# A change to a kernel

A Trainium2 kernel in raw Bass. Each change is traced through the code before it is run; then its result is given, and at the end why.

## The inputs

From the reference program:

~~~python
D_MODEL = 1024
BATCH = 1
SEQ = 256
DEPTH = 2
CHUNK = 64
MEM_LEN = 256
EPS = 1e-6
ROPE_THETA = 10000.0
MIX_WIDTH = D_MODEL // 2
A_HEAD_DIM = 64
A_HEADS = MIX_WIDTH // A_HEAD_DIM
A_KV_HEADS = A_HEADS // 4
A_WINDOW = 128
A_WIN_CHUNKS = A_WINDOW // CHUNK
B_BLOCK = 128
B_GROUPS = 4
B_GROUP_DIM = MIX_WIDTH // B_GROUPS
C_GROUPS = 8
C_CONV = 3
N_BRANCH = 3
X_HEADS = 4
X_HEAD_DIM = D_MODEL // X_HEADS
N_GROUPS = 4
EXPERTS_PER_GROUP = 8
N_EXPERTS = N_GROUPS * EXPERTS_PER_GROUP
TOP_K = 2
EXPERT_FF = D_MODEL // 2
MOE_BLOCK = 128
IN_WIDTHS = (A_HEADS * A_HEAD_DIM, A_KV_HEADS * A_HEAD_DIM, A_KV_HEADS * A_HEAD_DIM,
             MIX_WIDTH, MIX_WIDTH, MIX_WIDTH, MIX_WIDTH, MIX_WIDTH, N_BRANCH * D_MODEL)
IN_TOTAL = (A_HEADS + 2 * A_KV_HEADS) * A_HEAD_DIM + 5 * MIX_WIDTH + N_BRANCH * D_MODEL
kernel_name = 'hybrid_chunk_causal_swa_gmlp_shortconv_hmoe'
_drawn_inputs = setup_inputs
def setup_inputs(seed: int = 0) -> dict:
    key = jax.random.key(seed)
    ks = jax.random.split(key, 27)
    L, D = DEPTH, D_MODEL
    def nrm(k, shape, scale):
        return jax.random.normal(k, shape, jnp.float32) * scale
    return {
        'x': nrm(ks[0], (BATCH, SEQ, D), 1.0),
        'mem': nrm(ks[1], (BATCH, MEM_LEN, D), 1.0),
        'positions': jnp.broadcast_to(jnp.arange(SEQ, dtype=jnp.int32), (BATCH, SEQ)),
        'mix_norm': 1.0 + nrm(ks[2], (L, D), 0.05),
        'w_in': nrm(ks[3], (L, D, IN_TOTAL), D ** -0.5),
        'b_gate': nrm(ks[4], (L, N_BRANCH * D), 0.1),
        'attn_sinks': nrm(ks[5], (L, A_HEADS), 0.5),
        'gmlp_ln_g': 1.0 + nrm(ks[6], (L, MIX_WIDTH), 0.05),
        'gmlp_ln_b': nrm(ks[7], (L, MIX_WIDTH), 0.02),
        'gmlp_w_s': nrm(ks[8], (L, B_GROUPS, B_BLOCK, B_BLOCK), B_BLOCK ** -0.5),
        'gmlp_b_s': 1.0 + nrm(ks[9], (L, B_GROUPS, B_BLOCK), 0.1),
        'conv_w': nrm(ks[10], (L, C_CONV, MIX_WIDTH), C_CONV ** -0.5),
        'w_branch': nrm(ks[11], (L, N_BRANCH, MIX_WIDTH, D), MIX_WIDTH ** -0.5),
        'w_out': nrm(ks[12], (L, D, D), D ** -0.5),
        'xattn_norm': 1.0 + nrm(ks[13], (L, D), 0.05),
        'mem_norm': 1.0 + nrm(ks[14], (L, D), 0.05),
        'w_xq': nrm(ks[15], (L, D, D), D ** -0.5),
        'w_xkv': nrm(ks[16], (L, D, 2 * D), D ** -0.5),
        'w_xo': nrm(ks[17], (L, D, D), D ** -0.5),
        'ffn_norm': 1.0 + nrm(ks[18], (L, D), 0.05),
        'w_router_group': nrm(ks[19], (L, D, N_GROUPS), D ** -0.5),
        'b_router_group': nrm(ks[20], (L, N_GROUPS), 0.01),
        'w_router_expert': nrm(ks[21], (L, D, N_EXPERTS), D ** -0.5),
        'b_router_expert': nrm(ks[22], (L, N_EXPERTS), 0.01),
        'w_expert_in': nrm(ks[23], (L, N_EXPERTS, D, 2 * EXPERT_FF), D ** -0.5),
        'w_expert_out': nrm(ks[24], (L, N_EXPERTS, EXPERT_FF, D), EXPERT_FF ** -0.5),
        'final_norm': 1.0 + nrm(ks[25], (D,), 0.05),
    }
def setup_inputs(seed=0):
    import zlib
    import numpy as np
    out = dict(_drawn_inputs(seed))
    spreads = {}
    factors = {'attn_sinks': 8.0,
     'xattn_norm': 3.108,
     'mem_norm': 3.115,
     'b_router_expert': 2.929,
     'b_router_group': 3.493}
    for name, (base, spread) in spreads.items():
        noise = np.random.default_rng([zlib.crc32(name.encode()), seed]).standard_normal(out[name].shape)
        drawn = base * np.exp(spread * noise) if base else spread * noise
        out[name] = __import__('jax').numpy.asarray(drawn.astype(out[name].dtype))
    for name, factor in factors.items():
        out[name] = (out[name] * factor).astype(out[name].dtype)
    return out
~~~

## The kernel

This version passes the check below. Parts that the changes do not touch are left out, as marked.

~~~python
from contextlib import ExitStack
import numpy as np
import concourse.bass as bass
from concourse import mybir
F32 = mybir.dt.float32
F32R = mybir.dt.float32r
I32 = mybir.dt.int32
ALU = mybir.AluOpType
ACT = mybir.ActivationFunctionType
AX = mybir.AxisListType
P = 128
D = 1024
T = 256
L = 2
KC = D // P
TB = T // P
# ... lines 17 to 26 left out
UNIT = 4096
SPARE = (3, 3)
EI = 8
TURNS = NE // EI
ROW_MIX, ROW_GATE, ROW_CONV, ROW_XN, ROW_MN, ROW_FF, ROW_FIN = 0, 8, 32, 44, 52, 60, 68
ROWS = 76
C_ID, C_TRI, C_ROT, C_SWAP, C_RSW, C_INV, C_IOTA, C_IDX, C_THR, C_END = 0, 128, 256, 384, 512, 640, 641, 897, 898, 905
KV_UNITS = ["xk0", "xk1", "xv0", "xv1"]
# ... lines 35 to 37 left out
def plan_units():
    number, first_expert, pieces, at = {}, [], [], 0
    for layer in range(L):
# ... lines 41 to 57 left out
KV_JOBS = [("xk", 4), ("xv", 4)]
KV_LOAD_BEHIND = (15, 36, 54, 72)
KV_CAST_IN = (7, 13, 19, 25)
KV_PIECE_IN = (8, 9, 14, 15, 20, 21, 26, 27)
# ... lines 62 to 68 stand in the diff
        order += jobs(layer + 1, KV_JOBS) if layer + 1 < L else []
    order += jobs(L, [("norm0", 1), ("out", 4)])
    bank_of = {"xo": (0, 1, 4, 0), "htok": (5, 7, 2, 3), "router": 6, "moe": None, "place": 4, "start": 6, "table": 6}
    plan, used, at, held = {}, [0] * 8, 0, 0
    for key in order:
        early = key[0] > 0 and key[1] in ("xk", "xv")
        bank = 6 if early else bank_of.get(key[1], at % 8)
# ... lines 76 to 85 left out
        at = bank + 1
# ... lines 87 to 105 left out
def trunk(nc, A, out):
    with ExitStack() as ctx:
        def sb(name, shape, dt=F32):
# ... lines 109 to 111 left out
        def placed(name, shape, dt=F32):
            at = -(-nc.sbuf_base // 32) * 32
# ... lines 114 to 119 left out
        hT, hT_at = placed("hT", [P, KC, T])
# ... lines 121 to 123 left out
        psum = ctx.enter_context(nc.psum_tensor("banks", [P, 8, 512], F32))
        cst = sb("cst", [P, C_END])
        ones = sb("ones", [P, P])
        cosT = sb("cosT", [P, T])
        sinT = sb("sinT", [P, T])
        vec = sb("vec", [P, L, ROWS])
        sinks = sb("sinks", [P, L, 8])
        rbias = sb("rbias", [P, L, NG + NE])
        bs = sb("bs", [1, 512])
        stat = sb("stat", [P, 512])
        small = sb("small", [P, 96])
# ... lines 135 to 140 stand in the diff
        wsT = sb("wsT", [P, 4, P])
        tabi = sb("tabi", [1, 2 * 16 + 1], I32)
        zero = sb("zero", [P, P])
        mhat_dram = nc.dram_tensor("mhat", (P, KC * T), F32).ap()
        kv_dram = nc.dram_tensor("kv", (L, 2, P, KC * T), F32).ap()
        ident = cst[:, C_ID:C_ID + P]
# ... lines 147 to 172 left out
        next_mhat = over("next_mhat", whi_at, 2 * (UNIT // 2), KC, T, dt=F32)
        next_hi = over("next_hi", hT_at, 0, KC, T)
        next_lo = over("next_lo", whi_at, 2 * (UNIT // 2), KC, T)
        spare_lo = over("spare_lo", spare_at, 0, UNIT)
        m_lo = over("m_lo", arena_at, 2048, KC, T)
        m_hi = over("m_hi", arena_at, 4480, KC, T)
        k_made = region(6528, KC, T)
        v_made = region(0, TB, D)
        mem_raw = region(6528, TB, D)
        x_raw = region(8576, TB, D)
# ... lines 183 to 188 stand in the diff
        cb = region(1024, MC, T)
        merged = region(0, KC, T)
        merged_lo = over("merged_lo", arena_at, 0, KC, T)
        vtok = region(2048, 3, P)
        uT = region(2432, MC, T)
        yb_lo = over("yb_lo", arena_at, 2432, MC, T)
        vg = region(3456, TB, MW)
# ... lines 196 to 239 left out
            return r if r < R else r + SPARE[layer]
        bank_free = [sem(f"bank_free{i}") for i in range(8)]
        S = {n: sem(n) for n in (
            "acc_ready", "units_used", "act_step", "dve_step", "pool_step", "x_loaded", "mem_loaded", "cst_loaded", "small_loaded", "rows_loaded",
# ... lines 244 to 251 stand in the diff
        def moe_sems(tag):
            return {n: sem(f"{n}_{tag}") for n in (
                "sel_ready", "sel_used", "swt_turned", "swt_ready", "gathered", "xe_ready", "gu_ready", "silu_ready",
                "hid_ready", "hidT_ready", "y_done", "y_copied")}
        main_sems = moe_sems("main")
        extra_sems = [dict(moe_sems(f"extra{i}"), loaded=sem(f"extra_loaded{i}"), used=sem(f"extra_used{i}")) for i in range(L)]
# ... lines 258 to 273 left out
        def job_begin(pe, layer, name, i=0):
            bank, _, before = JOB[layer, name, i]
            if before:
                pe.wait_ge(bank_free[bank], before)
            return psum[:, bank, :]
        def job_wait(eng, layer, name, i=0):
            bank, ready, _ = JOB[layer, name, i]
            eng.wait_ge(S["acc_ready"], ready)
            return psum[:, bank, :]
        def free(layer, name, i=0):
            return bank_free[JOB[layer, name, i][0]]
        block = ctx.enter_context(nc.Block())
        @block.sync
        def _(sp):
# ... lines 288 to 303 left out
            def slot_is_free(u):
# ... lines 305 to 310 left out
                if before:
                    layer, name = before[0]
                    sp.wait_ge(S["acc_ready"], piece_job(layer, name, 0 if name == "kv" else 1)[1])
                else:
                    layer = max(i for i in range(L) if FIRST_EXPERT[i] <= u - R)
                    sp.wait_ge(S["units_used"], 3 * NE * layer + unit_at(layer, u - R - FIRST_EXPERT[layer]) + 1)
            def load_dense(layer, name):
                u = UNIT_NO[layer, name]
                src = source(layer, name)
                slot_is_free(u)
# ... lines 321 to 333 stand in the diff
                    load_dense(layer, name)
                    if name == "xq0":
                        w1 = A["w_expert_in"][layer].rearrange("e (h p k) n -> e h p (k n)", h=2, p=P)
                        if layer:
                            sp.wait_ge(S["acc_ready"], piece_job(layer, KV_UNITS[-1], 1)[1])
                        sp.dma_start(spare_units[0], w1[R // 3, R % 3]).then_inc(spare_loaded[0], 16)
                u0 = FIRST_EXPERT[layer]
                w1 = A["w_expert_in"][layer].rearrange("e (h p k) n -> e h p (k n)", h=2, p=P)
                w2 = A["w_expert_out"][layer].rearrange("e (p k) n -> e p (k n)", p=P)
                def expert_unit(place, e, x, loaded):
                    src = w1[bass.ds(e, 1), x] if x < 2 else w2[bass.ds(e, 1)]
                    sp.dma_start(place, src.squeeze(0)).then_inc(loaded, 16)
# ... lines 346 to 352 left out
                for n in range(R):
                    ring_unit(n)
                    if n == R - 1 and SPARE[layer] > 1:
                        sp.wait_ge(S["acc_ready"], piece_job(layer, "xo1", 1)[1])
                        spare_load(1)
                        sp.wait_ge(S["ssq_ready"], 4 * (layer + 1))
# ... lines 359 to 362 left out
                def next_kv_load(j):
                    name = KV_UNITS[j]
                    if j:
                        sp.wait_ge(S["acc_ready"], piece_job(layer + 1, KV_UNITS[j - 1], 1)[1])
                    else:
                        sp.wait_ge(S["mhat_stored"], 16)
                        sp.dma_start(next_mhat.rearrange("p a b -> p (a b)"), mhat_dram).then_inc(S["mhat_loaded"], 16)
                    sp.dma_start(spare_unit[:, :].rearrange("p (k n) -> p k n", k=KC), source(layer + 1, name)).then_inc(S["next_kv_loaded"], 16)
# ... lines 371 to 375 left out
                else:
                    with sp.Fori(0, TURNS - 1) as turn:
                        for n in range(head + R, head + R + 3 * EI):
                            _, slot = expert_place(layer, n)
                            sp.wait_ge(S["units_used"], turn * (3 * EI) + (3 * NE * layer + n - R + 1))
# ... lines 381 to 387 left out
                sp.sem_inc(X["used"], 1)
                sp.wait_ge(S["table_ready"], layer + 1)
                count = sp.value_load(tabi[0:1, 32:33], min_val=0, max_val=XB)
                with sp.If(count > 0):
                    with sp.Fori(0, count) as k:
                        e = sp.value_load(tabi[0:1, bass.ds(k, 1)], min_val=0, max_val=NE - 1)
                        sp.wait_ge(X["used"], k + 1)
# ... lines 395 to 398 left out
                sp.wait_ge(X["used"], count + 1)
                for x in range(3) if layer + 1 < L else []:
                    sp.sem_inc(slot_loaded[(u1 + x) % R], 16)
            for i in range(4):
                sp.wait_ge(S["out_ready"], i + 1)
                sp.dma_start(out[0].rearrange("(t p) d -> t p d", p=P)[i % 2, :, (i // 2) * 512:(i // 2) * 512 + 512],
                             arena[:, i * 512:(i + 1) * 512]).then_inc(S["stored"], 16)
            sp.wait_ge(S["stored"], 64)
        @block.gpsimd
        def _(pool):
            pool.memset(ones[:, :], 1.0).then_inc(S["pool_step"], 1)
        @block.scalar
        def _(act):
            steps = [0]
            def link(ins):
                steps[0] += 1
                ins.then_inc(S["act_step"], 1)
                act.wait_ge(S["act_step"], steps[0])
            def post(ins, stage):
                link(ins)
                act.sem_inc(S[stage], 1)
            split = [0]
            def split_to(layer, unit, half, ahead=2):
                while split[0] <= ahead_of(layer, unit, half, ahead):
                    n = split[0]
                    key = PIECES[n]
                    early = lambda piece: piece[0] > 0 and piece[1] in KV_UNITS
                    if early(key):
                        j = KV_UNITS.index(key[1])
                        act.wait_ge(S["next_kv_loaded"], 16 * (j + 1))
                        if j == 0:
                            act.wait_ge(S["units_used"], 3 * NE * (key[0] - 1) + R + 3)
                        else:
                            act.wait_ge(S["acc_ready"], piece_job(*PIECES[n - 2])[1])
                    else:
                        u = UNIT_NO[key[:2]]
                        act.wait_ge(slot_loaded[u % R], 16 * (u // R + 1))
                        if n >= HI:
                            before = PIECES[n - HI]
                            act.wait_ge(S["acc_ready"], piece_job(*((before[0], KV_UNITS[-1], 1) if early(before) else before))[1])
# ... lines 439 to 444 stand in the diff
            act.dma_start(rbias[:, :, NG:], A["b_router_expert"].unsqueeze(0).broadcast_to([P, L, NE])).then_inc(S["small_loaded"], 16)
            two = lambda acc: acc.rearrange("p (c t) -> p c t", c=2)
            def evac(layer, name, i, dst, signal, func=None, view=two):
                src = view(job_wait(act, layer, name, i))
                post(act.copy(dst, src) if func is None else act.activation(dst, src, func), signal)
                act.sem_inc(free(layer, name, i), 1)
            def root(no, layer, name):
# ... lines 452 to 458 stand in the diff
                    post(act.activation(hT[:, 2 * (j % 2):2 * (j % 2) + 2, :], two(acc), ACT.Square, accum_out=ssq[:, j:j + 1]), "ssq_ready")
                act.wait_ge(S["ssq_biased"], layer + 1)
                for tb in range(TB):
                    post(act.activation(rms_tok[:, tb:tb + 1], ssq[:, 2 + tb:3 + tb], ACT.Sqrt, bias=ssq_bias[:, tb:tb + 1],
                                        scale=1.0 / D), "rms_ready")
                n_x[0] += 1
            def x_squares():
                for i in range(4):
                    act.wait_ge(S["x_ready"], 4 * n_x[0] + i + 1)
                    post(act.activation(hT[:, 2 * i:2 * i + 2, :], xT[:, 2 * i:2 * i + 2, :], ACT.Square), "sq_ready")
                n_x[0] += 1
            def x_root(layer, name):
                root(n_norm[0], layer, name)
                n_norm[0] += 1
            def x_high():
                for i in range(4):
                    act.wait_ge(S["h_full"], 4 * (n_norm[0] - 1) + i + 1)
                    post(act.copy(h_hi[:, 2 * i:2 * i + 2, :], hT[:, 2 * i:2 * i + 2, :]), "h_high")
            def x_norm(layer, name, split_high):
                x_squares()
                x_root(layer, name)
                if split_high:
# ... lines 481 to 519 stand in the diff
            for layer in range(L):
                if layer:
                    split_to(layer, "q", 0)
                    x_norm(layer, "norm0", True)
                    act.wait_ge(S["stage_stored0"], 64)
                    act.wait_ge(S["stage_stored1"], 64)
                act.dma_start(wsr[:, :, :], A["gmlp_w_s"][layer].rearrange("g i j -> i g j")).then_inc(S["ws_loaded"], 16)
                act.dma_start(lnt[:, 0, :], A["gmlp_ln_g"][layer:layer + 1].broadcast_to([P, MW])).then_inc(S["ln_loaded"], 16)
                act.dma_start(lnt[:, 1, :], A["gmlp_ln_b"][layer:layer + 1].broadcast_to([P, MW])).then_inc(S["ln_loaded"], 16)
                act.dma_start(bs[0:1, :], A["gmlp_b_s"][layer].rearrange("g i -> (g i)").unsqueeze(0)).then_inc(S["ln_loaded"], 16)
                for l in range(L) if layer == 0 else ():
                    act.dma_start(gff[:, l, :].rearrange("p (h k) -> p h k", h=2),
                                  A["ffn_norm"][l].rearrange("(h p k) -> p h k", h=2, p=P)).then_inc(S["gff_loaded"], 16)
                act.dma_start(wr[:, :, 0:NG], A["w_router_group"][layer].rearrange("(k p) n -> p k n", p=P)).then_inc(S["wr_loaded"], 16)
                act.dma_start(wr[:, :, NG:], A["w_router_expert"][layer].rearrange("(k p) n -> p k n", p=P)).then_inc(S["wr_loaded"], 16)
# ... lines 535 to 569 left out
                for i in range(2):
                    acc = job_wait(act, layer, "pv", i)
# ... lines 572 to 580 left out
                for h in range(2):
                    for i in range(3):
                        for j in range(2):
                            split_to(layer, f"gate{i}{h}", j)
                            acc = job_wait(act, layer, f"gate{i}{h}", j)
                            if n >= 2:
                                act.wait_ge(S["sig_used"], n - 1)
                            for c in range(2):
                                col = ROW_GATE + i * KC + h * 4 + j * 2 + c
                                link(act.activation(sig[:, j, c * T:(c + 1) * T], acc[:, c * T:(c + 1) * T], ACT.Sigmoid,
                                                    bias=vec[:, layer, col:col + 1]))
                            act.sem_inc(free(layer, f"gate{i}{h}", j), 1)
                            act.sem_inc(S["sig_ready"], 1)
# ... lines 594 to 597 left out
                for i in range(4):
# ... lines 599 to 601 left out
                    act.wait_ge(S["merged_full"], 4 * layer + i + 1)
                    post(act.copy(h_hi[:, 2 * i:2 * i + 2, :], merged[:, 2 * i:2 * i + 2, :]), "merged_high")
                act.wait_ge(S["acc_ready"], JOB[layer, "br21", 1][1])
                act.wait_ge(S["merged_high"], 4 * layer + 4)
                act.wait_ge(S["merged_ready"], 4 * layer + 4)
                act.wait_ge(S[("k_stored", "stage_stored0")[layer]], (16, 64)[layer])
                act.wait_ge(S[("v_stored", "stage_stored1")[layer]], (16, 64)[layer])
                act.dma_start(kxT.rearrange("p a b -> p (a b)"), kv_dram[layer, 0]).then_inc(S["kv_loaded"], 16)
                act.dma_start(vx.rearrange("p a b -> p (a b)"), kv_dram[layer, 1]).then_inc(S["kv_loaded"], 16)
# ... lines 611 to 616 left out
                def turned(i):
                    hp, tb = i // 2, i % 2
                    acc = job_wait(act, layer, "xpt", i)
# ... lines 620 to 622 left out
                    act.sem_inc(free(layer, "xpt", i), 1)
                    act.sem_inc(S["xprobT_ready"], 1)
# ... lines 625 to 637 left out
                for i in range(4):
# ... lines 639 to 641 left out
                    acc = job_wait(act, layer, "xpv", i)
# ... lines 643 to 648 left out
                for j in range(4):
                    half, tb = j // 2, j % 2
                    acc = job_wait(act, layer, "htok", j)
                    post(act.activation(htok_hi[:, tb, half * 512:half * 512 + 512].rearrange("t (k p) -> t k p", k=4),
                                        acc.rearrange("t (p k) -> t k p", k=4), ACT.Copy, scale=rstd_tok[:, tb:tb + 1]), "htok_high")
                def router_exps():
                    act.wait_ge(S["r_shift"], layer + 1)
                    link(act.activation(rt[:, 20, 0:8], rt[:, 20, 0:8], ACT.Exp))
                    post(act.activation(rt[:, 21, 0:2], rt[:, 21, 0:2], ACT.Exp), "r_exp")
                    link(act.activation(small[:, 58:59], small[:, 95:96], ACT.Silu))
                router_exps()
                def next_kv(n):
# ... lines 661 to 667 stand in the diff
                        i = KV_PIECE_IN.index(n)
                        kind, i = i // 4, i % 4
                        stage = lnt[:, i % 2, :]
                        stored = S[f"stage_stored{i % 2}"]
                        if kind or i >= 2:
                            act.wait_ge(stored, 16 * (2 * kind + i // 2))
                        evac(layer + 1, ("xk", "xv")[kind], i, two(stage), "kv_made")
                        if kind == 0:
                            act.dma_start(kv_dram[layer + 1, 0][:, i * 512:(i + 1) * 512], stage).then_inc(stored, 16)
                        else:
                            act.dma_start(kv_dram[layer + 1, 1].rearrange("p (t d) -> p t d", t=TB)[:, :, i * 256:(i + 1) * 256],
                                          two(stage)).then_inc(stored, 16)
                act.wait_ge(S["gff_loaded"], 32)
                def experts(Q, turn, ne, after=lambda e: None):
                    n0 = turn * ne
                    for k in range(KC):
                        act.wait_ge(Q["gathered"], turn * 4 + (k // 2 + 1))
                        act.activation(xTe[:, k, 0:ne * SL], psum[:, (7, 5)[k // 2 % 2], k % 2 * T:k % 2 * T + ne * SL], ACT.Copy,
                                       scale=gff[:, layer, k:k + 1]).then_inc(Q["xe_ready"], 1)
                    for e in range(ne):
# ... lines 688 to 690 left out
                        act.copy(swt[:, e, :], psum[:, 7, 0:T]).then_inc(Q["swt_ready"], 1)
# ... lines 692 to 709 left out
        def _(dve):
            steps = [0]
            def link(ins):
                steps[0] += 1
                ins.then_inc(S["dve_step"], 1)
                dve.wait_ge(S["dve_step"], steps[0])
            def post(ins, stage):
                link(ins)
                dve.sem_inc(S[stage], 1)
            split = [0]
            def split_to(layer, unit, half, ahead=2):
                while split[0] <= ahead_of(layer, unit, half, ahead):
                    key = PIECES[split[0]]
                    dve.wait_ge(S["w_high"], split[0] + 1)
                    post(dve.tensor_tensor(piece_view(w_lo, *key), piece_view(ring, *key), high_view(*key).bitcast(F32),
                                           ALU.subtract), "w_split")
                    split[0] += 1
            def bc(v, n):
                return v.unsqueeze(2).broadcast_to([P, v.shape[1], n])
            two = lambda acc: acc.rearrange("p (c t) -> p c t", c=2)
            flat = lambda v: v.rearrange("p a b -> p (a b)")
            post(dve.memset(zero[:, :], 0.0), "zero_ready")
            post(dve.memset(small[:, 95:96], EPS), "eps_ready")
            n_norm, n_high, n_x, n_sum = [0], [0], [4], [0]
            def pair_sums(*pairs):
                for i in pairs:
# ... lines 736 to 742 stand in the diff
                link(dve.reciprocal(rstd, std))
                for i in range(5):
                    for k in (2 * i, 2 * i + 1) if i < 4 else ():
                        ins = dve.scalar_tensor_tensor(hT[:, k, :], xT[:, k, :], vec[:, layer, col + k:col + k + 1], rstd,
                                                       ALU.mult, ALU.mult)
                        if k % 2:
                            post(ins, "h_full")
                    if split_low and i:
                        n_high[0] += 1
                        dve.wait_ge(S["h_high"], n_high[0])
                        part = slice(2 * i - 2, 2 * i)
# ... lines 754 to 778 stand in the diff
                link(dve.tensor_copy(ang, posrow[:, :]))
                link(dve.tensor_scalar(ang, ang, inv, None, ALU.mult))
                C1, C2 = 6.28125, 0.0019350051879882812
                C3 = 2 * np.pi - C1 - C2
                for dst, ahead in ((sinT[:, :], 0.0), (cosT[:, :], 0.25)):
                    link(dve.tensor_scalar(turns_f, ang, 1.0 / (2 * np.pi), ahead, ALU.mult, ALU.add))
# ... lines 785 to 796 left out
            def add_x(layer, name, i):
                acc = job_wait(dve, layer, name, i)
                dst = xT[:, 2 * i:2 * i + 2, :]
                post(dve.tensor_tensor(dst, dst, two(acc), ALU.add), "x_ready")
                dve.sem_inc(free(layer, name, i), 1)
# ... lines 802 to 808 stand in the diff
                if layer == 0:
                    dve.wait_ge(S["k_stored"], 16)
                    dve.wait_ge(S["v_stored"], 16)
                link(dve.memset(kbd[:, :, :, :], 0.0))
# ... lines 813 to 815 left out
                cos2 = cosT[:, :].unsqueeze(1).broadcast_to([P, 2, T])
# ... lines 817 to 819 left out
                for i in range(3):
                    acc = two(job_wait(dve, layer, "rot", i))
                    link(dve.tensor_tensor(tmp, acc, sin2, ALU.mult))
                    dve.sem_inc(free(layer, "rot", i), 1)
# ... lines 824 to 828 left out
                    else:
                        swapped = job_wait(dve, layer, "rot", 3)
                        link(dve.tensor_tensor(kraw[:, 0, :], kraw[:, 0, :], cosT[:, :], ALU.mult))
                        link(dve.tensor_tensor(kraw[:, 1, :], swapped[:, 0:T], cosT[:, :], ALU.mult))
                        dve.sem_inc(free(layer, "rot", 3), 1)
# ... lines 834 to 837 left out
                    dve.sem_inc(S["qk_ready"], 1)
# ... lines 839 to 842 left out
                for i in range(4):
                    g, p = i // 2, i % 2
                    acc = job_wait(dve, layer, "s", i).rearrange("p (h k) -> p h k", h=4)
# ... lines 846 to 852 left out
                    dve.sem_inc(free(layer, "s", i), 1)
                    dve.sem_inc(S["s_shifted"], 1)
# ... lines 855 to 878 left out
                job_wait(dve, layer, "pt", 3)
# ... lines 880 to 913 left out
                def merged_part(i):
                    dve.wait_ge(S["merged_high"], 4 * layer + i + 1)
                    part = slice(2 * i, 2 * i + 2)
# ... lines 917 to 940 left out
                            dve.sem_inc(S["sig_used"], 1)
                            if i == 2:
                                dve.sem_inc(S["merged_full"], 1)
# ... lines 944 to 954 left out
                def shift(i):
# ... lines 956 to 961 left out
                    dve.sem_inc(free(layer, "xs", i), 1)
                    dve.sem_inc(S["xs_shifted"], 1)
                def scale(i):
# ... lines 965 to 969 left out
                def o_part(i):
                    dve.wait_ge(S["o_high"], 4 * layer + i + 1)
                    acc = job_wait(dve, layer, "xpv", i)
                    part = slice(2 * i, 2 * i + 2)
                    post(dve.tensor_tensor(o_lo[:, part, :], two(acc), h_hi[:, part, :].bitcast(F32), ALU.subtract), "o_ready")
                    dve.sem_inc(free(layer, "xpv", i), 1)
# ... lines 976 to 997 left out
                acc = job_wait(dve, layer, "router")
# ... lines 999 to 1001 left out
                dve.sem_inc(free(layer, "router"), 1)
# ... lines 1003 to 1024 left out
                def token_low(j):
                    half, tb = j // 2, j % 2
                    part = lambda v: v[:, tb, half * 512:half * 512 + 512].rearrange("t (k p) -> t k p", k=4)
                    dve.wait_ge(S["htok_high"], 4 * layer + j + 1)
                    acc = job_wait(dve, layer, "htok", j)
                    post(dve.scalar_tensor_tensor(part(htok_lo), acc.rearrange("t (p k) -> t k p", k=4), rstd_tok[:, tb:tb + 1],
                                                  part(htok_hi).bitcast(F32), ALU.mult, ALU.subtract), "htok_ready")
                    dve.sem_inc(free(layer, "htok", j), 1)
                token_low(0)
# ... lines 1034 to 1040 stand in the diff
                pl = acc[:, 0:TB * NE].rearrange("p (t n) -> p t n", t=TB)
                dve.wait_ge(S["mask_ready"], layer + 1)
                link(dve.scalar_tensor_tensor(place[:, :, :], pl, 1.0, mask[:, :, :], ALU.add, ALU.mult))
                link(dve.tensor_scalar(place[:, :, :], place[:, :, :], -1.0, None, ALU.add))
                link(dve.tensor_scalar(tab[0:NE, 0:7], thr[0:NE], acc[0:NE, 64:65], None, ALU.is_lt))
                dve.sem_inc(free(layer, "place"), 1)
# ... lines 1047 to 1075 left out
                def main_turn(turn, before=lambda: None, between=lambda: None, after=lambda e: None):
                    def build():
                        Q = main_sems
                        io = iota[:, 0:SL].unsqueeze(1).broadcast_to([P, EI, SL])
                        at = (turn - base) * EI
# ... lines 1081 to 1092 left out
                def extra_blocks():
                    link(dve.tensor_reduce(tab[0:NE, 8:9], tab[0:NE, 0:7], AX.X, ALU.add))
                    dve.sem_inc(S["extra_ready"], 1)
                def spans():
                    acc = job_wait(dve, layer, "start")
                    link(dve.tensor_copy(tab[0:NE, 9:10], acc[0:NE, T:T + 1]))
                    dve.sem_inc(free(layer, "start"), 1)
# ... lines 1100 to 1107 left out
                    dve.sem_inc(S["span_ready"], 1)
                def table():
                    acc = job_wait(dve, layer, "table")
                    link(dve.tensor_copy(tabi[0:1, 0:33], acc[0:1, T:T + 33]))
                    dve.sem_inc(free(layer, "table"), 1)
                    dve.sem_inc(S["table_ready"], 1)
# ... lines 1114 to 1126 left out
                with dve.If(count > 0):
                    with dve.Fori(0, count) as k:
                        e = dve.value_load(tabi[0:1, bass.ds(k, 1)], min_val=0, max_val=NE - 1)
                        b = dve.value_load(tabi[0:1, bass.ds(k + 16, 1)], min_val=0, max_val=7)
                        def build():
                            Q = extra_sems[layer]
# ... lines 1133 to 1152 left out
        def _(pe):
            def done(ins):
                ins.then_inc(S["acc_ready"], 1)
            def turn_in(name, src, loaded):
                pe.wait_ge(S[loaded], 16)
                for i in range(4):
                    acc = job_begin(pe, 0, name, i)
                    for c in range(2):
                        for tb in range(TB):
                            d = (2 * i + c) * P
                            ins = pe.transpose(acc[:, c * T + tb * P:c * T + (tb + 1) * P], src[:, tb, d:d + P], ident)
                    done(ins)
            n_norm = [0]
            def norm(layer, name):
                acc = job_begin(pe, layer, name)
                for i in range(4):
                    pe.wait_ge(S["sum_ready"], 4 * n_norm[0] + i + 1)
                    ins = pe.matmul(acc[:, 0:T], ones[:, :], hT[:, 2 * i, :], start=i == 0, stop=i == 3)
                done(ins)
                n_norm[0] += 1
# ... lines 1173 to 1176 left out
            def three(acc, w, x, kc, stationary, moving, waits=None):
                for k in range(kc):
                    if waits and k % 2 == 0:
                        waits(k // 2)
# ... lines 1181 to 1185 left out
            def dense(layer, unit, job, x, kc=KC, i0=0, waits=None, halves=(0, 1)):
                for half in halves:
                    w = piece(layer, unit, half)
                    acc = job_begin(pe, layer, job, i0 + half)
                    for c in range(2):
                        ins = three(acc[:, c * T:(c + 1) * T], w, x, kc, lambda a, k: w[a][:, k, c * P:(c + 1) * P],
                                    lambda b, k: x[b][:, k, :], waits if half == 0 and c == 0 else None)
                    done(ins)
            def dense_by_parts(layer, unit, job, x, waits, i0=0):
                w, acc = {}, {}
                for part, half in ((0, 0), (1, 0), (0, 1), (1, 1), (2, 0), (2, 1), (3, 0), (3, 1)):
                    if half == 0:
                        waits(part)
# ... lines 1199 to 1209 left out
            def dense_tokens(layer, unit, job, x, i0=0, halves=(0, 1)):
                for half in halves:
                    w = piece(layer, unit, half)
                    acc = job_begin(pe, layer, job, i0 + half)
                    for tb in range(TB):
                        ins = three(acc[:, tb * T:(tb + 1) * T], w, x, KC, lambda a, k: x[a][:, k, tb * P:(tb + 1) * P],
                                    lambda b, k: w[b][:, k, :])
                    done(ins)
            h, m, o = (h_hi, h_lo), (m_hi, m_lo), (h_hi, o_lo)
            n_h = [0]
            def h_part(i):
                pe.wait_ge(S["h_ready"], 4 * n_h[0] + i + 1)
# ... lines 1222 to 1238 stand in the diff
                if layer:
                    norm(layer, "norm0")
                dense_by_parts(layer, "q", "q", h, h_part)
                n_h[0] += 1
                w = piece(layer, "kv", 0)
                acc = job_begin(pe, layer, "k")
                done(three(acc[:, 0:T], w, h, KC, lambda a, k: w[a][:, k, 0:P], lambda b, k: h[b][:, k, :]))
                acc = job_begin(pe, layer, "v")
# ... lines 1247 to 1267 left out
                for i in range(4):
                    g, p = i // 2, i % 2
                    acc = job_begin(pe, layer, "s", i).rearrange("p (h k) -> p h k", h=4)
                    for half in range(2):
                        c = 2 * p + half
                        for hp in range(2):
                            q = qT[:, 2 * g + hp, c * 64:(c + 1) * 64]
                            rows = slice(half * 64, half * 64 + 64)
# ... lines 1276 to 1570 left out
def kernel(**inputs):
# ... lines 1572 to 1580 left out
    aps["cst"] = nc.dram_tensor("in_cst", (P, C_END), F32, kind="ExternalInput").ap()
# ... lines 1582 to 1585 left out
~~~

## The check

Each version is built for the chip and then run in the instruction-level simulator with its race detector on. The run must end, and the outputs must be finite and agree with the reference within bounds. A version can fail by a data race, a semaphore race, a deadlock, NaN or inf, wrong values, a read of memory that it has not written, or a refusal by the build. The simulator fills memory that was never written with NaN and refuses most reads of bytes that still belong to an earlier tile.

## Change 1, to the kernel above

~~~diff
--- before.py
+++ after.py
@@ -62,7 +62,7 @@
 def plan_jobs():
     def jobs(layer, table):
         return [(layer, row[0], i + (row[2] if len(row) > 2 else 0)) for row in table for i in range(row[1])]
-    order = jobs(0, [("mem", 4), ("vec", 2), ("memnorm", 1), ("x", 4), ("xk", 2), ("norm0", 1), ("xk", 2, 2), ("xv", 4)])
+    order = jobs(0, [("vec", 2), ("mem", 4), ("xk", 2), ("memnorm", 1), ("x", 4), ("xk", 2, 2), ("norm0", 1), ("xv", 4)])
     for layer in range(L):
         order += jobs(layer, ([("norm0", 1)] if layer else []) + MIX_JOBS)
         order += jobs(layer, [("moe", 4), ("place", 1), ("start", 1), ("table", 1)])
@@ -135,6 +135,8 @@
         ssq, ssq_bias, rms_tok, rstd_tok = small[:, 48:52], small[:, 52:54], small[:, 54:56], small[:, 56:58]
         rstd = stat[:, 0:T]
         std = stat[:, T:2 * T]
+        mem_diag = stat[:, T:2 * T]
+        mem_ssq, mem_rms, mem_rstd_tok = small[:, 60:62], small[:, 62:64], small[:, 64:66]
         wr = sb("wr", [P, KC, NG + NE])
         gff = sb("gff", [P, L, KC])
         lnt = sb("lnt", [P, 2, MW])
@@ -183,6 +185,7 @@
         vecrows = region(4096, L, P)[0:ROWS]
         mem_T = region(0, KC, T)
         posrow = lnt[:, 0, 0:T].bitcast(I32)
+        mem_rstd = lnt[:, 1, T:2 * T]
         qT = region(0, MC, T)
         kbd = region(1024, 2, 2, T)
         cx = region(0, MC, T)
@@ -244,8 +247,8 @@
             "ws_loaded", "ln_loaded", "wr_loaded", "x_ready", "mem_ready", "sq_ready", "sum_ready", "std_ready", "h_full", "h_high", "h_ready",
             "vec_ready", "angles", "rope_ready", "qraw_ready", "qk_ready", "v_ready", "gelu_ready", "ln_std", "ln_var", "vn_ready",
             "ws_ready", "ws_masked", "s_shifted", "s_exped", "prob_ready", "probT_ready", "c_ready", "y_full", "y_high", "y_ready",
-            "sig_ready", "sig_used", "merged_full", "merged_high", "merged_ready", "kv_made", "k_stored", "v_stored", "kv_loaded",
-            "mhat_ready", "mhat_stored", "mhat_loaded", "m_high", "m_ready", "next_kv_loaded", "stage_stored0", "stage_stored1",
+            "sig_ready", "sig_used", "merged_full", "merged_high", "merged_ready", "kv_made", "k_made", "k_stored", "v_stored", "kv_loaded",
+            "mem_squared", "mem_rooted", "mem_diag_ready", "mem_rstd_ready", "mhat_ready", "mhat_stored", "mhat_loaded", "m_high", "m_ready", "next_kv_loaded", "stage_stored0", "stage_stored1",
             "qx_ready", "xs_shifted", "xs_exped", "xprob_ready", "xprobT_ready", "o_high", "o_ready", "htok_high", "htok_ready", "gff_loaded", "wr_scaled", "ssq_ready", "ssq_biased", "rms_ready", "rstd_ready", "r_shift",
             "r_exp", "mask_ready", "extra_ready", "span_ready", "table_ready", "out_ready", "stored", "zero_ready", "eps_ready",
             "w_high", "w_split")}
@@ -321,13 +324,9 @@
                 _, kc, n = src.shape
                 sp.dma_start(ring[:, u % R, 0:kc * n].rearrange("p (k n) -> p k n", k=kc), src).then_inc(slot_loaded[u % R], 16)
             sp.dma_start(mem_raw, A["mem"][0].rearrange("(t p) d -> p t d", p=P)).then_inc(S["mem_loaded"], 16)
+            load_dense(0, KV_UNITS[0])
             sp.dma_start(x_raw, A["x"][0].rearrange("(t p) d -> p t d", p=P)).then_inc(S["x_loaded"], 16)
-            for src, at in ((A["mix_norm"], ROW_MIX), (A["b_gate"], ROW_GATE), (A["conv_w"].rearrange("l k n -> l (k n)"), ROW_CONV),
-                            (A["xattn_norm"], ROW_XN), (A["mem_norm"], ROW_MN), (A["ffn_norm"], ROW_FF),
-                            (A["final_norm"].unsqueeze(0).broadcast_to([L, D]), ROW_FIN)):
-                rows = src.rearrange("l (r p) -> r l p", p=P)
-                sp.dma_start(vecrows[at:at + rows.shape[0], :, :], rows).then_inc(S["rows_loaded"], 16)
-            for name in KV_UNITS:
+            for name in KV_UNITS[1:]:
                 load_dense(0, name)
             for layer in range(L):
                 for name in MIX_UNITS[3:] if layer else MIX_UNITS:
@@ -439,6 +438,11 @@
                     post(act.copy(high_view(*key), piece_view(ring, *key)), "w_high")
                     split[0] += 1
             act.dma_start(cst[:, :], A["cst"]).then_inc(S["cst_loaded"], 16)
+            for src, at in ((A["mix_norm"], ROW_MIX), (A["b_gate"], ROW_GATE), (A["conv_w"].rearrange("l k n -> l (k n)"), ROW_CONV),
+                            (A["xattn_norm"], ROW_XN), (A["mem_norm"], ROW_MN), (A["ffn_norm"], ROW_FF),
+                            (A["final_norm"].unsqueeze(0).broadcast_to([L, D]), ROW_FIN)):
+                rows = src.rearrange("l (r p) -> r l p", p=P)
+                act.dma_start(vecrows[at:at + rows.shape[0], :, :], rows).then_inc(S["rows_loaded"], 16)
             act.dma_start(posrow[:, :], A["positions"].broadcast_to([P, T])).then_inc(S["small_loaded"], 16)
             act.dma_start(sinks[:, :, :], A["attn_sinks"].unsqueeze(0).broadcast_to([P, L, 8])).then_inc(S["small_loaded"], 16)
             act.dma_start(rbias[:, :, 0:NG], A["b_router_group"].unsqueeze(0).broadcast_to([P, L, NG])).then_inc(S["small_loaded"], 16)
@@ -452,7 +456,7 @@
                 acc = job_wait(act, layer, name)
                 post(act.activation(std, acc[:, 0:T], ACT.Sqrt, bias=small[:, 95:96], scale=1.0 / D), "std_ready")
                 act.sem_inc(free(layer, name), 1)
-            n_norm, n_x = [1], [0]
+            n_norm, n_x = [0], [0]
             def token_roots(layer):
                 for j in range(4):
                     acc = job_wait(act, layer, "htok", j)
@@ -481,39 +485,53 @@
                     x_high()
             def memory_high(layer, memory, high):
                 for k in range(KC):
-                    if layer == 0:
-                        act.wait_ge(S["mhat_ready"], k // 2 + 1)
-                    post(act.activation(high[:, k, :], memory[:, k, :], ACT.Copy,
+                    post(act.activation(high[:, k, :], memory(k), ACT.Copy,
                                         scale=vec[:, layer, ROW_MN + k:ROW_MN + k + 1]), "m_high")
-            def make_k(layer, between=lambda: None):
-                for i in range(4):
-                    split_to(layer, f"xk{i // 2}", i % 2)
-                    evac(layer, "xk", i, k_made[:, 2 * i:2 * i + 2, :], "kv_made")
-                    if i == 1:
-                        between()
-                act.dma_start(kv_dram[layer, 0], k_made.rearrange("p a b -> p (a b)")).then_inc(S["k_stored"], 16)
-            def make_v(layer):
-                for i in range(4):
-                    split_to(layer, f"xv{i // 2}", i % 2)
-                    evac(layer, "xv", i, v_made[:, :, i * 256:i * 256 + 256], "kv_made")
-                act.dma_start(kv_dram[layer, 1], v_made.rearrange("p a b -> p (a b)")).then_inc(S["v_stored"], 16)
+            def v_part(i):
+                acc = two(job_wait(act, 0, "xv", i))
+                for tb in range(TB):
+                    post(act.activation(v_made[:, tb, i * 256:i * 256 + 256], acc[:, tb, :], ACT.Copy,
+                                        scale=mem_rstd_tok[:, tb:tb + 1]), "kv_made")
+                act.sem_inc(free(0, "xv", i), 1)
             act.wait_ge(S["eps_ready"], 1)
+            link(act.activation(small[:, 58:59], small[:, 95:96], ACT.Sqrt))
+            act.wait_ge(S["vec_ready"], 1)
+            memory_high(0, lambda k: two(job_wait(act, 0, "mem", k // 2))[:, k % 2, :], m_hi)
+            split_to(0, "xk0", 0, ahead=0)
+            split_to(0, "xk0", 1, ahead=0)
+            for tb in range(TB):
+                post(act.activation(hT[:, 0:4, :].rearrange("p a b -> p (a b)"), mem_raw[:, tb, :], ACT.Square,
+                                    accum_out=mem_ssq[:, tb:tb + 1]), "mem_squared")
+            post(act.activation(mem_rms, mem_ssq, ACT.Sqrt, bias=small[:, 95:96], scale=1.0 / D), "mem_rooted")
             for i in range(4):
+                act.wait_ge(S["m_ready"], 2 * i + 2)
                 evac(0, "mem", i, mem_T[:, 2 * i:2 * i + 2, :], "mem_ready")
-                post(act.activation(hT[:, 2 * i:2 * i + 2, :], mem_T[:, 2 * i:2 * i + 2, :], ACT.Square), "sq_ready")
-            root(0, 0, "memnorm")
+            split_to(0, "xk1", 0, ahead=0)
+            acc = job_wait(act, 0, "memnorm")
+            post(act.copy(mem_rstd, acc[:, 0:T]), "mem_rstd_ready")
+            act.sem_inc(free(0, "memnorm"), 1)
+            split_to(0, "xk1", 1, ahead=0)
             for i in range(4):
                 evac(0, "x", i, xT[:, 2 * i:2 * i + 2, :], "x_ready")
-            split_to(0, "xk0", 0, ahead=0)
-            act.wait_ge(S["vec_ready"], 1)
-            memory_high(0, mem_T, m_hi)
+            x_squares()
+            split_to(0, "xv0", 0, ahead=0)
+            act.wait_ge(S["mhat_ready"], 4)
             act.dma_start(mhat_dram, mem_T.rearrange("p a b -> p (a b)")).then_inc(S["mhat_stored"], 16)
-            split_to(0, "xk0", 0)
-            x_squares()
-            make_k(0, lambda: x_root(0, "norm0"))
+            split_to(0, "xv0", 1, ahead=0)
+            x_root(0, "norm0")
+            split_to(0, "xv1", 0, ahead=0)
             x_high()
+            act.wait_ge(S["k_made"], 4)
+            act.dma_start(kv_dram[0, 0], k_made.rearrange("p a b -> p (a b)")).then_inc(S["k_stored"], 16)
             act.wait_ge(S["mhat_stored"], 16)
-            make_v(0)
+            v_part(0)
+            split_to(0, "xv1", 1, ahead=0)
+            v_part(1)
+            split_to(0, "q", 0, ahead=0)
+            v_part(2)
+            split_to(0, "q", 1, ahead=0)
+            v_part(3)
+            act.dma_start(kv_dram[0, 1], v_made.rearrange("p a b -> p (a b)")).then_inc(S["v_stored"], 16)
             for n, table in enumerate((sinT, cosT)):
                 act.wait_ge(S["angles"], n + 1)
                 post(act.activation(table[:, :], table[:, :], ACT.Sin), "rope_ready")
@@ -661,7 +679,7 @@
                     if n == KV_CAST_IN[0] - 1:
                         act.wait_ge(S["mhat_loaded"], 16)
                         act.wait_ge(S["units_used"], 3 * NE * layer + R + 3)
-                        memory_high(layer + 1, next_mhat, next_hi)
+                        memory_high(layer + 1, lambda k: next_mhat[:, k, :], next_hi)
                     if n in KV_CAST_IN:
                         split_to(layer + 1, KV_UNITS[KV_CAST_IN.index(n)], 1, ahead=0)
                     if n in KV_PIECE_IN:
@@ -736,7 +754,6 @@
                     n_sum[0] += 1
                     dve.wait_ge(S["sq_ready"], n_sum[0])
                     post(dve.tensor_tensor(hT[:, 2 * i, :], hT[:, 2 * i, :], hT[:, 2 * i + 1, :], ALU.add), "sum_ready")
-            pair_sums(0, 1, 2, 3)
             def norm(col, layer, split_low):
                 dve.wait_ge(S["std_ready"], n_norm[0] + 1)
                 n_norm[0] += 1
@@ -754,25 +771,39 @@
                         post(dve.tensor_tensor(h_lo[:, part, :], hT[:, part, :], h_hi[:, part, :].bitcast(F32), ALU.subtract), "h_ready")
             def memory_low(layer, memory, high, low):
                 for k in range(KC):
-                    dve.wait_ge(S["m_high"], KC * layer + k + 1)
-                    post(dve.scalar_tensor_tensor(low[:, k, :], memory[:, k, :], vec[:, layer, ROW_MN + k:ROW_MN + k + 1],
+                    dve.wait_ge(S["m_high"], KC * layer + k // 2 * 2 + 2)
+                    post(dve.scalar_tensor_tensor(low[:, k, :], memory(k), vec[:, layer, ROW_MN + k:ROW_MN + k + 1],
                                                   high[:, k, :].bitcast(F32), ALU.mult, ALU.subtract), "m_ready")
             for i in range(2):
                 acc = job_wait(dve, 0, "vec", i)
                 post(dve.tensor_copy(vec[:, i, :], acc[:, 0:ROWS]), "vec_ready")
                 dve.sem_inc(free(0, "vec", i), 1)
-            dve.wait_ge(S["std_ready"], 1)
-            n_norm[0] = 1
-            link(dve.reciprocal(rstd, std))
+            def k_part(i):
+                acc = two(job_wait(dve, 0, "xk", i))
+                post(dve.tensor_tensor(k_made[:, 2 * i:2 * i + 2, :], acc, mem_rstd.unsqueeze(1).broadcast_to([P, 2, T]),
+                                       ALU.mult), "k_made")
+                dve.sem_inc(free(0, "xk", i), 1)
+            memory_low(0, lambda k: two(job_wait(dve, 0, "mem", k // 2))[:, k % 2, :], m_hi, m_lo)
+            split_to(0, "xk0", 1, ahead=0)
+            dve.wait_ge(S["mem_rooted"], 1)
+            link(dve.reciprocal(mem_rstd_tok, mem_rms))
+            for tb in range(TB):
+                post(dve.tensor_scalar(mem_diag[:, tb * P:(tb + 1) * P], ident, mem_rstd_tok[:, tb:tb + 1], None, ALU.mult),
+                     "mem_diag_ready")
+            split_to(0, "xk1", 0, ahead=0)
+            dve.wait_ge(S["mem_rstd_ready"], 1)
+            k_part(0)
+            k_part(1)
+            split_to(0, "xk1", 1, ahead=0)
+            pair_sums(0, 1, 2, 3)
+            split_to(0, "xv0", 0, ahead=0)
             for i in range(4):
+                dve.wait_ge(S["mem_ready"], i + 1)
                 part = mem_T[:, 2 * i:2 * i + 2, :]
-                post(dve.tensor_tensor(part, part, rstd.unsqueeze(1).broadcast_to([P, 2, T]), ALU.mult), "mhat_ready")
-                dve.sem_inc(S["h_full"], 1)
-            memory_low(0, mem_T, m_hi, m_lo)
-            split_to(0, "xk0", 1, ahead=0)
-            dve.wait_ge(S["x_ready"], 4)
-            pair_sums(0, 1, 2, 3)
-            split_to(0, "xk1", 1, ahead=0)
+                post(dve.tensor_tensor(part, part, mem_rstd.unsqueeze(1).broadcast_to([P, 2, T]), ALU.mult), "mhat_ready")
+            k_part(2)
+            split_to(0, "xv0", 1, ahead=0)
+            k_part(3)
             def angles():
                 dve.wait_ge(S["small_loaded"], 64)
                 ang, turns_f = lnt[:, 0, T:2 * T], lnt[:, 1, 0:T]
@@ -802,7 +833,7 @@
             for layer in range(L):
                 norm(ROW_MIX, layer, True)
                 if layer == 0:
-                    split_to(0, "xv0", 1, ahead=0)
+                    split_to(0, "xv1", 1, ahead=0)
                     angles()
                 split_to(layer, "q", 0)
                 split_to(layer, "q", 1)
@@ -1034,7 +1065,7 @@
                 token_low(1)
                 def next_kv(n):
                     if n == KV_CAST_IN[0] - 1:
-                        memory_low(layer + 1, next_mhat, next_hi, next_lo)
+                        memory_low(layer + 1, lambda k: next_mhat[:, k, :], next_hi, next_lo)
                     if n in KV_CAST_IN:
                         split_to(layer + 1, KV_UNITS[KV_CAST_IN.index(n)], 1, ahead=0)
                 acc = job_wait(dve, layer, "place")
@@ -1222,17 +1253,21 @@
             def m_part(layer):
                 return lambda i: pe.wait_ge(S["m_ready"], KC * layer + 2 * i + 2)
             pe.wait_ge(S["cst_loaded"], 16)
-            turn_in("mem", mem_raw, "mem_loaded")
             pe.wait_ge(S["rows_loaded"], 16 * 7)
             for layer in range(L):
                 acc = job_begin(pe, 0, "vec", layer)
                 done(pe.transpose(acc[:, 0:ROWS], vecrows[:, layer, :], ident[0:ROWS, 0:ROWS]))
+            turn_in("mem", mem_raw, "mem_loaded")
+            dense(0, "xk0", "xk", m, waits=m_part(0))
             pe.wait_ge(S["pool_step"], 1)
-            norm(0, "memnorm")
+            acc = job_begin(pe, 0, "memnorm")
+            for tb in range(TB):
+                pe.wait_ge(S["mem_diag_ready"], tb + 1)
+                ins = pe.matmul(acc[:, tb * P:(tb + 1) * P], ones[:, :], mem_diag[:, tb * P:(tb + 1) * P], start=True, stop=True)
+            done(ins)
             turn_in("x", x_raw, "x_loaded")
-            dense(0, "xk0", "xk", m, waits=m_part(0))
+            dense(0, "xk1", "xk", m, i0=2)
             norm(0, "norm0")
-            dense(0, "xk1", "xk", m, i0=2)
             for i in range(2):
                 dense_tokens(0, f"xv{i}", "xv", m, i0=2 * i)
             for layer in range(L):
~~~

### Trace

1. The diff in order.
   - Job plan: `vec` first, then `mem`, two `xk`, `memnorm`, `x`, two `xk`, `norm0`, `xv`.
   - Names: `mem_diag` on `stat[:, T:2*T]`, `mem_ssq/rms/rstd_tok` on `small[:, 60:66]`, `mem_rstd` on `lnt[:, 1, T:2*T]`; five semaphores.
   - SP: `xk0` is loaded before `x`; the seven row loads move to the ACT queue.
   - ACT: `n_norm` starts at 0; memory is cast from PSUM; squares give per-token sums; `v_part` scales by token.
   - DVE: `memory_low` from PSUM, diagonal build, `k_part`, later mhat, new split order.
   - PE: `vec`, `mem`, `xk0`, a diagonal broadcast for `memnorm`, `x`, `xk1`, `norm0`, `xv`.

2. Job banks. By `at % 8`: vec 0,1; mem 2,3,4,5; xk 6,7; memnorm 0; x 1,2,3,4; xk 5,6; norm0 7; xv 0,1,2,3. Both orders hold 20 jobs, so the next job starts at bank 4 as before. PE issues vec 2, mem 4, xk 2, memnorm, x 4, xk 2, norm0, xv 4, matching the ordinals of `acc_ready`. Each bank gets one release per job: vec from DVE, mem and x by the ACT `evac`, xk by `k_part`, memnorm by the explicit `sem_inc`, norm0 by `root`, and xv by `v_part`.

3. Do ACT and DVE meet in one mem bank? The Trainium skill's PSUM page says two engines in one bank and quadrant collide even when both only read. ACT posts `m_high` per k. DVE waits for `k // 2 * 2 + 2`: for k=0, 2; k=3, 4; k=7, 8. Both ACT reads of a bank are therefore over, and ACT is in the next bank. The later `evac` waits `m_ready` 2, 4, 6, 8, after both DVE reads of its bank. PE re-enters bank 2 only after that release. The suspicion closes on these two waits.

4. Arena. m_lo covers 2048..4095, vecrows 4096..4351, m_hi 4480..6527, mem_raw and k_made 6528..8575, x_raw from 8576, and mem_T and v_made 0..2047. Does `k_part(0)` overwrite mem_raw too early? It waits `mem_rstd_ready`, posted by ACT after both Square reads; the PE transposes finished before the mem jobs were signalled. v_made overwrites mem_T after `mhat_stored` 16, whose DMA follows `mhat_ready` 4. Nothing overlaps unordered here.

5. stat and lnt. DVE writes mem_diag after `mem_rooted`; PE reads each half after `mem_diag_ready` 1 and 2. ACT next writes `std` in `x_root`, after the norm0 job, later than memnorm on PE. mem_rstd is written by ACT and read by DVE in k_part and mhat. `angles` uses `lnt[:, 0, T:2*T]` and `lnt[:, 1, 0:T]`, disjoint from it; the ACT load into `lnt[:, 1, :]` follows `angles`, later on DVE than `k_part(3)`. `small[:, 60:66]` has unseen neighbours, but DVE waits `v_stored` before layer 0's mixing work, past the last token scale.

6. The numbers. Square over `mem_raw[:, tb, :]` has 1024 elements, as `hT[:, 0:4, :]` does, and sums per token on its partition. ones times the diagonal gives the reciprocal root of token j in column j on every row. k is [feature, token], so the column factor fits. v is [token, tb, feature], so `mem_rstd_tok[:, tb:tb+1]` fits. ROW_MN is already in m_hi and m_lo. mhat is still mem_T times mem_rstd, what layer 1 expects. The second `start=True` in memnorm's bank clears bits and not data, by that PSUM page; nothing accumulates across the halves.

7. Counts after removals. ACT has one fewer `std_ready`, and DVE's `n_norm` now begins at 0, so norm0 waits 1. `h_full` loses the four manual increments, and `x_high` waits 1..4 with `n_norm` 1. `sq_ready` and `sum_ready` lose four each; DVE runs `pair_sums` once and PE no longer calls `norm` for memory, so its wait is 1..4. `kv_made` was 4+4 and is now 4 parts times 2 blocks, again 8, so a hidden wait on the total is unchanged. `m_ready` stays 8 for layer 0. The removed `x_ready` wait on DVE is covered, because `sq_ready` 4 follows it on ACT.

8. Deadlock. Pieces: xk0 0,1; xk1 2,3; xv0 4,5; xv1 6,7; q 8,9. HI is hidden; take 3 and test 2 as well. ACT casts 0,1 without waiting. DVE finishes memory_low, splits 0,1, and PE runs xk0. ACT squares, posts mem_rooted, evacuates mem, and casts 2 (HI=2 needs job 0, which does not need ACT). DVE builds the diagonal; PE does memnorm; ACT copies it; DVE splits 2, which ACT cast before. k_part(0,1) free banks 6 and 7. ACT casts 3 after xk job 0 or 1, evacuates x, squares, and casts 4. DVE splits 3, sums, splits 4, and makes mhat.

9. Continuation. ACT casts 5 after piece 2 (or 3), whose PE job needs bank 5 from mem 3 and bank 6 from k_part(0). Both are free. DVE does k_part(2), split 5, k_part(3). ACT waits for norm0; PE has bank 7 and sums. Piece 6 waits for job 3 (or 4); xv0 half 0 has its low part already, so either works. `x_high` and DVE norm alternate. ACT then stores k after `k_made` 4, does v_part(0), casts 7 after job 4 or 5, does v_part(1), and casts 8. DVE splits 6,7 after norm. v_part(2) needs xv1 half 0, whose split 6 is ready. Cast 9 needs piece 6 (or 7), then v_part(3). No cycle appears.

10. Initial reads. vec reaches ACT through `vec_ready` 1, which covers layer 0. ident reaches DVE through `cst_loaded` on PE and then `acc_ready`. mem_raw reaches ACT through `mem_loaded` on PE and the mem jobs. All seven row DMAs are waited for together at 112, so completion order among them does not matter. EPS is behind `eps_ready`. The operands are legal: k_part has one PSUM input, and DMA touches no PSUM.

11. Layer 1. `memory_low` waits 10, 10, 12 up to 16, all reached by ACT; next_lo shares bytes with next_mhat, but column k is overwritten only after ACT's cast of k. `next_kv` still uses `evac`, which is kept.

12. Forecast: no fault found. The riskiest new access is the double reading of the mem banks by ACT and DVE, closed by `k // 2 * 2 + 2` and by `act.wait_ge(S["m_ready"], 2 * i + 2)`. What remains is risk in omitted lines such as the h_hi placement. A pass is expected.

Verdict before the run: it passes the check (chance of passing: 83 in 100).

### Result

The version passed the check. It also gave the right result on a Trainium2 chip.

## Why change 1 passed

A near version failed with a data race:

~~~text
PsumBankConflict: PSUM bank conflict (core 0): DVE READ(banks) and the earlier Activation READ(banks) both use PSUM bank 2, partitions 0-31, and nothing orders them: the earlier instruction is Activation instruction #15 and engine DVE is only synchronized with Activation instructions through #14.
Prior Instruction I-833 : ACT Activation wait:S[acc_ready]>=3 out=[dt.float32r@m_hi_60_set+256:[[2048, 128], [1, 256]]] in=[dt.float32@banks_set+1280:[[4096, 128], [1, 256]], 0, dt.float32@vec_set+53:[[152, 128], [1, 1]], 0] func=ActivationFunctionType.Copy  update:S[act_step]++1
[cut]
~~~

From that version to this one:

~~~diff
--- before.py
+++ after.py
@@ -772,5 +772,5 @@
             def memory_low(layer, memory, high, low):
                 for k in range(KC):
-                    dve.wait_ge(S["m_high"], KC * layer + k + 1)
+                    dve.wait_ge(S["m_high"], KC * layer + k // 2 * 2 + 2)
                     post(dve.scalar_tensor_tensor(low[:, k, :], memory(k), vec[:, layer, ROW_MN + k:ROW_MN + k + 1],
                                                   high[:, k, :].bitcast(F32), ALU.mult, ALU.subtract), "m_ready")
~~~

The place most likely to break is the memory cast, which now reads PSUM on two engines. ACT's `memory_high` and DVE's `memory_low` both read `two(job_wait(act, 0, "mem", k // 2))[:, k % 2, :]` or its DVE twin, so columns 2i and 2i+1 share one bank.

`dve.wait_ge(S["m_high"], KC * layer + k // 2 * 2 + 2)` makes DVE wait for both ACT reads of the pair. The near version waited for `KC * layer + k + 1`. At k=0 that is 1, so DVE could read bank 2 while ACT read its second half. The message shows this: bank 2, ACT input offset 1280 = 2*512 + 256, which is k=1, after `acc_ready` 3, the first `mem` job behind two `vec` jobs. DVE was ordered only through ACT instruction #14, likely the k=0 cast.

In the kernel before the change `mem_T` was in SBUF, so `k + 1` was enough. The rule comes from the message and from the Trainium skill's page on PSUM: two engines in one bank and quadrant collide, two reads included. The other direction is held by `act.wait_ge(S["m_ready"], 2 * i + 2)` before ACT's `evac` reads the bank again.

The trace in hindsight. The forecast was right, and step 3 decided it: waits of 2, 2, 4, 4 up to 8 against ACT's posts, then `m_ready` 2, 4, 6, 8 before the evacuations. Step 8 is false twice. "ACT casts 0,1 without waiting": `split_to` waits on `slot_loaded`; only the job wait is absent. "job 0, which does not need ACT": it needs ACT's `m_high` and `w_high` posts, which ACT issues before cast 2, so no cycle arises. Steps 8 and 9 tried guessed values of `HI`, and steps 5 and 12 left neighbours in `small` and the place of `h_hi` open; the pass settles these for the simulator, and the correct chip result agrees.

To carry over. When an operand read by two engines element by element moves from SBUF to PSUM, recount each wait per bank, since a read of one half can collide with the other engine's read of the other half.
